# A change to a kernel

A Trainium2 kernel in raw Bass. Each change is traced through the code before it is run; then its result is given, and at the end why.

## The inputs

From the reference program:

~~~python
D_MODEL = 1024
BATCH = 1
SEQ = 512
DEPTH = 2
HEAD_DIM = 64
A_Q_HEADS = 8
A_KV_HEADS = 2
WINDOW = 128
ROPE_DIM = HEAD_DIM // 4
ROPE_THETA = 500000.0
B_HEADS = 4
B_DK = 64
B_DV = 64
C_HEADS = 4
C_DK = 64
C_DV = 64
CONV_WIDTH = 4
CHUNK = 64
D_FF = -(-8 * D_MODEL // (3 * 256)) * 256
D_MIX = A_Q_HEADS * HEAD_DIM + B_HEADS * B_DV + C_HEADS * C_DV
C_CONV_CH = C_HEADS * (2 * C_DK + C_DV)
IN_SIZES = (A_Q_HEADS * HEAD_DIM, A_KV_HEADS * HEAD_DIM, A_KV_HEADS * HEAD_DIM,
            B_HEADS * B_DK, B_HEADS * B_DK, B_HEADS * B_DV, B_HEADS * B_DV,
            C_CONV_CH, C_HEADS * C_DV, C_HEADS, C_HEADS)
D_IN = sum(IN_SIZES)
NORM_EPS = 1e-6
GRID_W = 64
CTX_LEN = 256
A_HEADS = 8
A_HEAD_DIM = 64
ROPE_THETA_2 = 10000.0
Q_BLOCK = 128
B_HEAD_DIM = 128
B_CHUNK = 128
B_CONV = 3
POOL_WINDOWS = (2, 4, 8, 16)
POOL_GROUP = D_MODEL // 4
N_EXPERTS = 16
EC_FACTOR = 2
D_EXPERT = 1024
A_Q = A_HEADS * A_HEAD_DIM
A_KV = A_KV_HEADS * A_HEAD_DIM
def setup_inputs(seed=0):
    out = dict(first_inputs(seed))
    for name, value in second_inputs(seed + 1).items():
        if name != "x":
            out[name + "_2"] = value
    return out
def setup_inputs(seed=0):
    import zlib
    import numpy as np
    out = dict(_drawn_inputs(seed))
    spreads = {}
    factors = {'attn_q_norm': 8.0,
     'attn_k_norm': 8.0,
     'attn_sinks': 8.0,
     'hgrn_out_norm': 5.556,
     'gdn_out_norm': 7.043,
     'ctx_2': 3.091,
     'g_norm1_2': 8.0,
     'g_norm2_2': 6.673,
     'g_qnorm_2': 8.0,
     'g_knorm_2': 8.0,
     'g_hnorm_2': 8.0,
     'g_final_2': 2.965}
    for name, (base, spread) in spreads.items():
        noise = np.random.default_rng([zlib.crc32(name.encode()), seed]).standard_normal(out[name].shape)
        drawn = base * np.exp(spread * noise) if base else spread * noise
        out[name] = __import__('jax').numpy.asarray(drawn.astype(out[name].dtype))
    for name, factor in factors.items():
        out[name] = (out[name] * factor).astype(out[name].dtype)
    return out
~~~

## The kernel

This version passes the check below. Parts that the changes do not touch are left out, as marked.

~~~python
from contextlib import ExitStack
import numpy as np
import concourse.bass as bass
from concourse import mybir
ALU = mybir.AluOpType
ACT = mybir.ActivationFunctionType
F32 = mybir.dt.float32
I32 = mybir.dt.int32
F32R = mybir.dt.float32r
AX = mybir.AxisListType
P = 128
D = 1024
KB = D // P
T = 512
NT = T // P
TC = 256
NC = TC // P
FF = 2816
FB = FF // P
E = 16
CAP = 2 * T // E
EPS = 1e-6
RING = 8
PANEL = 2048
H1 = 4
LEVELS = (64, 32, 16, 8, 4, 2, 1)
NEG = -1e30
POOLS = (2, 4, 8, 16)
CTX_BLOCKS = (4, 5, 10, 11, 12, 13, 14, 15, 16, 17, 22)
M_BACK = (1, 0, 5, 4, 3, 2)
PROJ_PANELS = ((14, 15), (20, 21), (16, 17), (12, 13), (18, 19), (8, 9), (0, 1), (2, 3), (4, 5), (22,), (6, 7), (10, 11))
PROJ_ORDER = sum(PROJ_PANELS, ())
CONV_AT = {PROJ_ORDER.index(14 + b): b for b in range(6)}
PROJ_GATES = (20, 21, 12, 13)
HEADS_AT = 10
HEAD_BLOCKS = (14, 15, 0, 1, 2, 3, 4, 16, 17)
PANEL_ENDS = {PROJ_ORDER.index(blocks[-1]): s for s, blocks in enumerate(PROJ_PANELS)}
PAD = 8
# ... lines 39 to 46 stand in the diff
    row, col = i[:, None], i[None, :]
    c = {}
    c["ident"] = row == col
    c["ones"] = np.ones((P, P))
    c["halves"] = row // 64 == col // 64
    for g in range(2):
        c[f"dup{g}"] = row == g * 64 + col % 64
    c["upto"] = row <= col
    c["below"] = row < col
    c["from"] = row >= col
    rope = np.zeros((P, P))
    axial = np.zeros((P, P))
    for m in range(P):
        base, d = m // 64 * 64, m % 64
        if d < 8:
            rope[base + d + 8, m] = -1
        elif d < 16:
            rope[base + d - 8, m] = 1
        if d % 32 < 16:
            axial[m + 16, m] = -1
        else:
            axial[m - 16, m] = 1
    c["rot_rope"] = rope
    c["rot_axial"] = axial
    c["iota"] = np.broadcast_to(1 + np.arange(CAP)[None, :], (P, CAP))
    d = i % 64
    half = 8
    freq = np.zeros(P)
    inv = (np.float32(500000.0) ** (-np.arange(half, dtype=np.float32) * np.float32(2.0) / np.float32(16))).astype(np.float32)
    freq[d < 16] = inv[d[d < 16] % 8]
    c["freq"] = freq[:, None]
    first = {}
    for s in LEVELS:
        first[f"level{s}"] = (row // (2 * s) == col // (2 * s)) & (row % (2 * s) < s) & (col % (2 * s) >= s)
    first["resets"] = np.broadcast_to((np.arange(T) % P != 0)[None, :], (P, T))
    kj = np.arange(2 * P)[None, :]
    delta = row + P - kj
    ok = (delta >= 0) & (delta < P)
    first["band"] = np.where(ok, 0.0, NEG)
    first["band0"] = np.where(ok & (kj >= P), 0.0, NEG)
# ... lines 87 to 100 left out
def packed(tables):
    at, n = {}, 0
    for name, a in tables.items():
        at[name] = (n, n + a.shape[1])
        n += a.shape[1]
    return np.ascontiguousarray(np.concatenate([np.asarray(a, np.float32) for a in tables.values()], 1)), at
# ... lines 107 to 112 left out
def parameters(a):
    t = {}
    for l in range(2):
# ... lines 116 to 130 left out
        t[f"router{l}"] = np.asarray(a["w_router_2"][l]).reshape(KB, P, E).transpose(1, 0, 2).reshape(P, KB * E)
# ... lines 132 to 144 left out
        self.weights, self.layer, self.v, self.cond, self.to = weights, layer, v, cond, to
# ... lines 146 to 162 left out
SIGNALS = {
    "x_in": "DMA: x has landed", "const_in": "DMA: constants, parameters, tables, positions",
# ... lines 165 to 188 left out
    "b_z": "VectorE: clamped logits", "b_ez": "ScalarE: exp(-z)", "b_f": "VectorE: forget gates", "b_lf": "ScalarE: their logs",
# ... lines 190 to 197 left out
    "g_gates": "TensorE: the gates by tokens", "g_gates_sb": "ScalarE: in SBUF, exp(-b), exp(a_log)",
# ... lines 199 to 213 left out
    "ctx_in": "DMA: the context and the layer's tables", "pool_in": "DMA: the pooling tables",
    "lin_c": "TensorE: a block of the context's projection", "proj_c": "ScalarE: in SBUF",
    "m_gates": "TensorE: gates by tokens", "m_raw": "ScalarE: in SBUF", "m_tok": "TensorE: a tile of v or k by tokens",
    "m_tok_sb": "ScalarE: in SBUF", "m_sp": "VectorE: gates with bias", "m_ln": "ScalarE: log(1 + exp(-|f|))",
    "m_lf": "VectorE: log forget gates", "m_b": "TensorE: their sums", "m_b_sb": "ScalarE: in SBUF",
    "m_a": "VectorE: input gates less the sums", "m_rows": "TensorE: a step's row of them, on all partitions",
# ... lines 220 to 227 left out
    "r_tok": "TensorE: h by tokens, half a tile", "r_tok_sb": "ScalarE: in SBUF", "r_aff": "VectorE: affinities",
    "r_affT": "TensorE: turned", "r_affT_sb": "ScalarE: in SBUF", "r_thr": "VectorE: each expert's 64th largest",
    "r_thr_rows": "TensorE: on all partitions", "r_thr_sb": "ScalarE: in SBUF", "r_marks": "VectorE: marks to be counted",
    "r_count": "TensorE: their running counts", "r_slots": "TensorE: affinities of a slot's token",
    "r_gates": "VectorE: a slot's gate", "selT": "TensorE: a tile's selection, turned", "selT_sb": "ScalarE: in SBUF", "x_sel": "TensorE: a pair's tokens", "x_sel_sb": "ScalarE: in SBUF",
    "e_gate": "TensorE: a pair's gates", "e_up": "TensorE: its ups", "e_exp": "ScalarE: silu(gate)",
    "e_act": "VectorE: silu(gate) up", "aT": "TensorE: turned", "aT_sb": "ScalarE: in SBUF",
    "e_down": "TensorE: a pair's output", "y_sb": "ScalarE: gated, upper halves", "y_lo": "VectorE: lower halves", "pooled": "VectorE: a pooled group",
}
TAKES = {
# ... lines 238 to 246 left out
    "m_state": "b_state", "krep_pad": "b_kd", "r_slots": "b_score",
}
def build(nc, args, out, par):
    a = args
    general, first_t, even_t, pool_t = (packed(t)[1] for t in constants())
    with ExitStack() as ctx:
# ... lines 253 to 262 left out
        proj_all, work, small = (plain[n] for n in ("proj", "work", "small"))
        proj = proj_all[:, :].rearrange("p (k t) -> p k t", k=23)
        ps = ctx.enter_context(nc.psum_tensor("ps", [P, 8, 512], F32))
        sem = {name: ctx.enter_context(nc.semaphore(name)) for name in SIGNALS if name not in TAKES}
        sem |= {name: sem[other] for name, other in TAKES.items()}
        slot_in = [ctx.enter_context(nc.semaphore(f"slot_in{r}")) for r in range(RING + len(SPARE))]
# ... lines 269 to 275 left out
        def cut(buffer, start, size, **shape):
            v = buffer[:, start:start + size]
            if not shape:
                return v
            names_ = " ".join(shape)
            return v.rearrange(f"p ({names_}) -> p {names_}", **shape)
# ... lines 282 to 286 left out
        creps = [cut(mixflat, at, KB * 32, k=KB, r=32) for at in (3072, 3328)]
        mod_rows = cut(mixflat, 3584, 512, b=2, n=256)
        creps_late, mod_rows_late = cut(proj_all, 10240, KB * 32, k=KB, r=32), cut(proj_all, 10496, 512, b=2, n=256)
        hflat = h.rearrange("p k t -> p (k t)")
        ones, ident, halves = const("ones"), const("ident"), const("halves")
        def two(buffer, at):
            return cut(buffer, at, 2 * T, b=2, t=T)
        def four(buffer, at):
            return cut(buffer, at, 4 * T, h=4, t=T)
        hbuf = h.rearrange("p k t -> p (k t)")
        sq, rstd = two(work, 1024), two(work, 2048)
        sq_mix, sq_proj, sq_work = (cut(v, at, KB * T, k=KB, t=T) for v, at in ((proj_all, 4096), (proj_all, 0), (work, 0)))
# ... lines 299 to 313 left out
        b_near, b_far = (cut(work, at, 1024, s=2, g=8, t=64) for at in (1024, 2048))
        b_mask, b_left = cut(proj_all, 0, 7 * 64, n=7, t=64), cut(proj_all, 1024, 1024, s=2, g=8, t=64)
# ... lines 316 to 318 left out
        g_Xc, g_Y = cut(proj_all, 2048, 1024, g=16, t=64), four(work, 4096)
        g_Yq = g_Y.rearrange("p h (c u t) -> p (h c) u t", u=2, t=64)
        g_vt, g_kdt = cut(proj_all, 4096, 1024, c=4, f=256), cut(proj_all, 5120, 1024, c=4, f=256)
        g_kb = two(proj_all, 9216)
        g_qk, g_L = four(hbuf, 0), four(hbuf, 2048)
        g_al = (cut(proj_all, 3072, 1024, g=16, t=64), cut(hbuf, 2048, 1024, g=16, t=64))
        g_eg = two(proj_all, 1024)
        g_s = cut(work, 7168, 256, b=2, e=P)
        g_rhs, g_vnew, g_stmp = work[:, 7424:7680], work[:, 6144:6400], cut(work, 6400, 256, b=2, e=P)
        g_g, g_beta, g_gt, g_tot, g_kdf, g_last = (stats[:, 64 + 16 * i:80 + 16 * i] for i in range(6))
        g_sp = stats[:, 160:224]
        x_ctx = cut(proj_all, 0, 2048, k=KB, t=TC)
        hc_lo, hc_hi = cut(work, 0, 2048, k=KB, t=TC), cut(work, 2048, 2048, k=KB, t=TC)
        block_hi = [cut(work, at, 1024, k=KB, n=P) for at in (4096, 5120)]
        e_sq, e_rstd, c_sq = two(proj_all, 14 * T), two(proj_all, 16 * T), cut(proj_all, 10 * T, 2048, k=KB, t=TC)
        c_rstd = cut(proj_all, 18 * T, T, b=2, t=TC)
        e_dst, c_dst = two(proj_all, 16 * T), cut(proj_all, 2 * T, T, b=2, t=TC)
        e_in_sq, e_in_rstd = e_dst, two(proj_all, 14 * T)
        def ctx_proj(i):
            if 2 <= i < 8:
                return work[:, 6144 + (i - 2) * TC:6144 + (i - 1) * TC]
            if i in (1, 10):
                return {1: proj_all[:, 22 * T:22 * T + TC], 10: proj_all[:, 5 * T:5 * T + TC]}[i]
            at = even_t["mask_b"][1] + {0: 0, 8: 1, 9: 2}[i] * TC
            return stage_tables[:, at:at + TC]
        e_krep, e_vtok = cut(hbuf, 0, 1536, g=2, t=768), cut(hbuf, 1536, 768, j=6, f=P)
        e_prob, e_probT = cut(work, 0, 1536, i=2, k=768), cut(work, 1536, 1536, i=2, j=6, q=P)
        e_den = stats[:, 64:96]
        m_kt, m_vt = cut(hbuf, 0, 3072, j=6, f=T), cut(work, 0, 3072, j=6, f=T)
        m_wT, m_z = cut(hbuf, 3072, 1024, i=8, t=P), cut(work, 3072, 1024, i=8, e=P)
        m_h = cut(work, 4096, 2048, j=4, f=T)
        m_wt_raw, m_kw, m_tmp = (cut(proj_all, 1024 * i, 1024, i=8, t=P) for i in range(3))
        m_raw = stats[:, 336:432]
        m_ig, m_lf, m_b, m_a, m_tot = (cut(stats, 96 + 48 * i, 48, d=2, n=24) for i in range(5))
        (m_n, m_prev, m_M, m_end, m_neg, m_wi, m_floor, m_ws, m_dec, m_rs, m_rm, m_am, m_u, m_v) = (
            stats[:, 336 + 8 * i:344 + 8 * i] for i in range(14))
        r_aff, r_gt, r_eq, r_sel, r_slot, r_tmp = (cut(stats, 64 * i, 64, n=4, e=E) for i in range(6))
        r_top, r_need, r_max, r_thr = stats[:, 384:392], stats[:, 392:408], stats[:, 408:412], stats[:, 412:428]
        r_affT, r_thr_rows, r_raw = two(work, 6144), work[:, 7168:7296], work[:, 7296:7424]
# ... lines 358 to 364 stand in the diff
        out_home = {}
        def by_columns(w, n, width=256, halve=False, homes=()):
            for n0 in range(0, n, width):
                n1 = min(n0 + width, n)
                if homes:
                    out_home[len(halved)] = homes[n0 // width]
                if halve:
                    halved.append(len(panels))
                panels.append((w[:, n0:n1].rearrange("(k p) n -> p k n", p=P), KB, n1 - n0))
        def by_rows(w, rows_, half):
            for k0 in range(0, rows_, 4):
                k1 = min(k0 + 4, rows_)
                v = w[k0 * P:k1 * P, half * 512:half * 512 + 512]
                halved.append(len(panels))
                panels.append((v.rearrange("(k p) n -> p k n", p=P), k1 - k0, 512))
        even_blocks = []
        def modulation_panels(plan):
            for vec in plan:
                for j in range(4):
                    v = a[vec.weights][vec.layer][2 * j * P:(2 * j + 2) * P, vec.v * D:(vec.v + 1) * D]
                    panels.append((v.rearrange("(k p) n -> p k n", p=P), 2, D))
        modulation_panels(PLANS["start"])
        for l in range(2):
            for blocks in PROJ_PANELS:
                by_columns(a["w_in"][l][:, blocks[0] * P:min(blocks[-1] * P + P, 2824)], min(len(blocks) * P, 2824 - blocks[0] * P),
                           halve=True)
            modulation_panels(PLANS[f"layer{l}"])
            by_columns(a["w_out"][l], D, halve=True, homes=OUT_HOMES)
            for j in range(0, FF, 256):
                by_columns(a["w_gate"][l][:, j:j + 256], 256, halve=True)
                by_columns(a["w_up"][l][:, j:j + 256], 256, halve=True)
            for half in range(2):
                by_rows(a["w_down"][l], FB, half)
        expert_start = []
        def expert_panels(l):
            expert_start.append(len(panels))
            for e in range(0, E, 2):
                for w in ("w_exp_gate", "w_exp_up", "w_exp_down"):
                    for j in range(4):
                        for s in range(2):
                            if e == E - 2 and w == "w_exp_down":
# ... lines 406 to 409 left out
                            panels.append((v.rearrange("(k p) n -> p k n", p=P), 2, D))
# ... lines 411 to 419 left out
        by_columns(a["w_out_even"][0], D, halve=True, homes=OUT_HOMES)
        expert_panels(0)
        by_columns(a["w_in_odd"][0], D, halve=True)
# ... lines 423 to 425 left out
        last, uses = [None] * (RING + len(SPARE)), [0] * (RING + len(SPARE))
        for n in range(len(panels)):
            layers = [l for l in range(2) if 8 <= n - expert_start[l] < 12 * E]
            open_ = list(range(RING))
            for l in layers:
                pair_ = (n - expert_start[l]) // 24
                open_ += [RING + i for i, (_, _, until) in enumerate(SPARE) if pair_ <= until]
                for i in range(RING, RING + len(SPARE)):
# ... lines 434 to 441 left out
        def slot(n):
            _, k, width = panels[n]
            if seat[n] >= RING:
                where, start, _ = SPARE[seat[n] - RING]
                if where == "act":
                    whole = proj_all[:, start:start + width]
                    return bass.AP(tensor=whole.tensor, offset=whole.offset, ap=[whole.ap[0], [2048, k], [1, width]])
                return cut({"y": proj_all, "h": hflat, "gates": work, "tables": stage_tables}[where], start, k * width, k=k, n=width)
# ... lines 450 to 452 left out
        panel_hi = [cut(work, at, PANEL) for at in (5120, 1024)]
        def panel_high(s):
            _, k, width = panels[halved[s]]
            if s in out_home:
                where, start = out_home[s]
                return cut(proj_all if where == "proj" else work, start, k * width, k=k, n=width)
# ... lines 459 to 461 left out
        def ff_high(k):
            if 4 <= k < 20:
                return (mix if k < 12 else h)[:, (k - 4) % 8, :]
            at = {0: 4096, 1: 4608, 2: 0, 3: 512, 20: 3072, 21: 3584}[k]
            return work[:, at:at + T]
        def even_block(s):
            n, at, width = even_blocks[s]
            return slot(n)[:, :, at:at + width], block_hi[s % 2][:, :, 0:width]
# ... lines 470 to 485 left out
        def _(sp):
            for n, (src, k, width) in enumerate(panels):
                if follows[n] is not None:
                    sp.wait_ge(sem["panel_used"], follows[n] + 1)
                elif seat[n] >= RING:
                    l = int(n >= expert_start[1])
                    where = SPARE[seat[n] - RING][0]
                    if where == "h":
                        sp.wait_ge(sem["r_tok_sb"], 8 * (l + 1))
                    elif where == "gates":
# ... lines 496 to 502 left out
        def _(pe):
            due = Due(sem)
            at, free, splits = [0], [0], [0]
            def mm(o, lhsT, rhs, start, stop, signal=None, **kw):
                i = pe.matmul(o, lhsT, rhs, start=start, stop=stop, **kw)
                if signal:
                    i.then_inc(sem[signal], 1)
                elif free[0]:
                    i.then_inc(sem["panel_used"], free[0])
                    free[0] = 0
# ... lines 513 to 520 left out
            def panel():
                n = at[0]
                at[0] += 1
# ... lines 524 to 577 left out
            def project_halved(blocks, rhs, tail=0, signal="lin", used="proj"):
                width_ = blocks + (tail > 0)
                for m in range(width_):
# ... lines 581 to 587 left out
                    s = slice(m % 2 * P, m % 2 * P + width)
# ... lines 589 to 595 left out
            def project_in():
# ... lines 597 to 605 left out
                for i, b in enumerate(PROJ_ORDER):
# ... lines 607 to 614 left out
                    s = slice(at_ * P, at_ * P + width)
# ... lines 616 to 633 left out
            def project_out(gated):
                def block(m, w, ks):
                    s = slice(m % 2 * P, m % 2 * P + P)
# ... lines 637 to 680 left out
            def windows(l):
# ... lines 682 to 691 left out
                def scores(hd):
                    q = slice(hd % 2 * 64, hd % 2 * 64 + 64)
# ... lines 694 to 737 left out
            def hgrn(l):
                chunk_turns(proj[:, 10:12, :], 2, 4, "b_v")
                for n in range(len(LEVELS) + 1):
# ... lines 741 to 748 left out
                    for pair in range(2):
                        for c in range(NT):
                            for j in range(1 if n == 1 else 2):
                                lo = c * P + 64 * j
                                at = lo + 64 if n == 1 else lo
                                for s in range(2):
                                    r = slice(s * 64, s * 64 + 64)
                                    last = pair == s == 1 and c == NT - 1 and (n == 1 or j)
                                    mm(ps[64 * j:64 * j + 64, n % 2 * 2 + s, pair * 256 + c * 64:pair * 256 + c * 64 + 64],
                                       k[r, pair, lo:lo + 64], q[r, pair, at:at + 64], True, True,
# ... lines 759 to 770 left out
                for c in range(NT):
                    pe.wait_ge(*due("b_state"))
                    for b in range(2):
                        for s in range(2):
                            r = slice(s * 64, s * 64 + 64)
                            for at, scores in ((c * P, b_left), (c * P + 64, b_near)):
                                mm(ps[r, b, at:at + 64], b_s[:, b, r], b_e[:, b, at:at + 64], True, False)
                                mm(ps[r, b, at:at + 64], b_vt[:, c, b * P + s * 64:b * P + s * 64 + 64],
# ... lines 779 to 784 left out
            def delta(l):
# ... lines 786 to 806 left out
                for n in range(2):
                    if n == 0:
                        pe.wait_ge(*due("g_kb"))
                    for hd in range(H1):
                        r = slice(hd % 2 * 64, hd % 2 * 64 + 64)
# ... lines 812 to 822 left out
                lower, upper = slice(0, 64), slice(64, P)
# ... lines 824 to 866 left out
                for c in range(NT):
                    cs = slice(c * P, c * P + P)
# ... lines 869 to 876 left out
                    for b in range(2):
                        for s in range(2):
                            r = slice(s * 64, s * 64 + 64)
# ... lines 880 to 890 left out
            def swiglu():
# ... lines 892 to 904 left out
                for half in range(2):
                    if half:
                        pe.wait_ge(*due("ff", 2))
                    for k0 in range(0, FB, 4):
# ... lines 909 to 911 left out
                        for k in range(k0, min(k0 + 4, FB)):
                            if half == 0:
                                pe.wait_ge(*due("lo"))
                            for m in range(4):
                                s = slice(m * P, m * P + P)
# ... lines 917 to 986 left out
            def attention():
# ... lines 988 to 997 left out
                def scores(i):
                    hd, n = unit(i)
                    r = slice(hd % 2 * 64, hd % 2 * 64 + 64)
# ... lines 1001 to 1113 left out
                vector(5, 0)
                mod_turn(5, 0)
                pe.wait_ge(*due("m_h"))
                due("mod_ready")
                for hd in range(4):
                    for j in range(4):
                        turn(ps[:, 2 + hd, j * P:j * P + P], m_h[:, j, hd * P:hd * P + P], "m_hT" if j == 3 else None)
            def experts(l):
                router = par[f"router{l}"][0]
                for k in range(KB):
                    pe.wait_ge(*due("h"))
                    for n in range(NT):
                        mm(ps[32 * n:32 * n + 32, 0, 0:P], params[:, router + k * E:router + k * E + 32],
                           h[:, k, n * P:n * P + P], k == 0, k == KB - 1, "r_logits" if n == NT - 1 and k == KB - 1 else None)
                pe.wait_ge(*due("r_raw_sb"))
                turn(ps[:, 1, 0:P], r_raw, "r_turned")
                pe.wait_ge(*due("r_aff"))
                for n in range(NT):
                    turn(ps[0:E, 1, n * P:n * P + P], r_aff[:, n, :], "r_affT" if n == NT - 1 else None)
                for n in range(NT):
                    for half in range(2):
                        if n:
                            pe.wait_ge(*due("r_tok_sb"))
                        for j in range(4):
                            k = half * 4 + j
                            turn(ps[:, 4 + half, j * P:j * P + P], h[:, k, n * P:n * P + P], "r_tok" if j == 3 else None)
                due("r_tok_sb", 2)
                pe.wait_ge(*due("r_thr"))
                turn(ps[:, 2, 0:E], r_thr_rows[0:E, :], "r_thr_rows", E)
                for marks in (r_eq, r_sel):
                    pe.wait_ge(*due("r_marks"))
                    mm(ps[:, 3, 0:64], const("upto"), marks.rearrange("p n e -> p (n e)"), True, False)
                    for n in range(1, NT):
                        mm(ps[:, 3, n * E:64], ones, marks.rearrange("p n e -> p (n e)")[:, 0:64 - n * E], False,
                           marks is r_sel and n == NT - 1, "r_count" if marks is r_sel and n == NT - 1 else None)
                    if marks is r_eq:
                        mm(ps[:, 3, 0:64].rearrange("p (n e) -> p n e", n=4), ones,
                           r_need.unsqueeze(1).to_broadcast([P, 4, E]), False, True, "r_count")
                def turn_selection(n, bank):
# ... lines 1153 to 1163 stand in the diff
                            mm(ps[:, 6 + m // 4, m % 4 * P:m % 4 * P + P], h_tok[:, n, m * P:m * P + P],
                               sel[:, n, p * P:p * P + P], n == 0, n == NT - 1,
                               "x_sel" if m % 4 == 3 and n == NT - 1 else None)
                def pair(banks, lhs, signal, arriving=(), source=None):
                    for j in range(4):
                        if j in arriving:
                            pe.wait_ge(*due(source))
                        w = [panel(), panel()]
                        for kk in range(2):
                            k = 2 * j + kk
                            for half in range(2):
                                for e in range(2):
                                    s = slice(e * 64, e * 64 + 64)
# ... lines 1177 to 1182 stand in the diff
                        pe.wait_ge(*due("down_x", filled[bank] + 1 - added[0]))
                        added[0] = filled[bank] + 1
                def combine(pairs, m, bank):
                    claim(bank)
                    for p in pairs:
                        s = slice(m * P, m * P + P)
                        mm(ps[:, bank, :], rounded(y_hi[:, p % 4, s]), rounded(selT[:, p, :]), p == pairs[0], False)
                        mm(ps[:, bank, :], rounded(y_lo[:, p % 4, s]), rounded(selT[:, p, :]), False, p == pairs[-1],
                           "down" if p == pairs[-1] else None)
                    filled[bank] = combined[0]
# ... lines 1193 to 1203 stand in the diff
                        turn_selection(gate_tiles[p][0], 6)
                    sources, blocks = combining.get(p, ((), ()))
                    for m in blocks[:2]:
# ... lines 1207 to 1218 stand in the diff
                        gather(p + 1)
# ... lines 1220 to 1227 stand in the diff
                        pe.wait_ge(*due("selT_sb"))
                    if p < 7:
                        pair(4, e_actT, "e_down", (0, 2), "aT_sb")
                for half in range(2):
                    for j in range(2):
                        if half == 0:
                            pe.wait_ge(*due("aT_sb"))
                        if half and j:
                            pe.wait_ge(*due("y_lo"))
                            for m in range(4):
                                combine(last_pairs, m, m)
                        w = [panel(), panel()]
                        for k in range(4 * j, 4 * j + 4):
                            for e in range(2):
                                s = slice(e * 64, e * 64 + 64)
                                mm(ps[s, 4 + half, :], e_actT[:, k, s], w[e][:, k % 4, :],
                                   k == 0, k == KB - 1, "e_down" if k == KB - 1 and e else None)
                        free[0] += 2
                pe.wait_ge(*due("y_lo"))
                for m in range(4, KB):
                    combine(last_pairs, m, m)
                square_sums(sq_work, 0)
                due("down_x", combined[0] - added[0])
            def pooling():
                w = panel()
                for g in range(4):
                    pe.wait_ge(*due("pooled"))
                    for m in range(2):
                        for k in range(2):
                            mm(ps[:, 2 * g + m, :], w[:, 2 * g + k, m * P:m * P + P], proj[:, 8 + 2 * g + k, :],
                               k == 0, k == 1, "down" if k else None)
                free[0] += 1
                square_sums(sq_proj, 0)
            def layer(l):
                due("h", KB)
                project_in()
                barrier()
                windows(l)
                barrier()
                hgrn(l)
                barrier()
                delta(l)
                barrier()
                project_out(True)
# ... lines 1272 to 1308 left out
        def _(act):
# ... lines 1310 to 1315 left out
            def to(signal, ins):
                ins.then_inc(sem[signal], 1)
# ... lines 1318 to 1373 left out
            def root(bank):
                act.wait_ge(*due("sq_sum", KB))
                link(f(rstd[:, 1, :], ps[:, bank, :], ACT.Ln, scale=1.0 / D, bias=EPS))
# ... lines 1377 to 1497 left out
            def delta(l):
# ... lines 1499 to 1516 left out
                for s in range(2):
                    r = slice(64 * s, 64 * s + 64)
# ... lines 1519 to 1522 left out
                for hd in range(H1):
                    r = slice(hd % 2 * 64, hd % 2 * 64 + 64)
# ... lines 1525 to 1538 left out
                def copy_half(signal, v, half, rows=slice(0, P)):
# ... lines 1540 to 1547 left out
                for half in range(2):
                    copy_half("g_x", g_Xc, half, slice(64, P))
# ... lines 1550 to 1595 left out
            def norms_even():
                def root_of(sums, r, tmp):
                    link(f(tmp, sums, ACT.Ln, scale=1.0 / D, bias=EPS))
# ... lines 1599 to 1727 left out
                        to("m_exp", f(m_wt_raw, m_wt_raw, ACT.Exp))
                        act.wait_ge(*due("m_wT"))
                        to("m_wT_sb", f(m_wT, ps[:, 0:2, :].rearrange("p b (i t) -> p (b i) t", i=4), ACT.Copy))
                row_out(5, 0)
                act.wait_ge(*due("m_ss"))
                link(f(stats[:, 16:32], stats[:, 0:16], ACT.Ln, scale=1.0 / P, bias=EPS))
                to("m_rs", f(stats[:, 16:32], stats[:, 16:32], ACT.Exp, scale=-0.5))
                split_panel()
                split_mix(0, 4)
            def experts(l):
                act.wait_ge(*due("r_logits"))
                to("r_raw_sb", f(r_raw, ps[:, 0, 0:P], ACT.Copy))
                act.wait_ge(*due("r_sub"))
                to("r_exp", f(r_aff, r_aff, ACT.Exp))
                act.preload_act_table_set("silu_and_others")
                act.wait_ge(*due("r_affT"))
                to("r_affT_sb", f(r_affT[0:E, 0, :], ps[0:E, 1, :], ACT.Copy))
                for i in range(8):
                    n, half = i // 2, i % 2
                    act.wait_ge(*due("r_tok"))
                    to("r_tok_sb", f(h_tok[:, n, half * 512:half * 512 + 512], ps[:, 4 + half, :], ACT.Copy))
                act.wait_ge(*due("r_thr_rows"))
                to("r_thr_sb", f(r_thr, ps[:, 2, 0:E], ACT.Copy))
                def selected():
                    for half in range(2):
                        act.wait_ge(*due("x_sel"))
                        to("x_sel_sb", f(x_sel[:, 4 * half:4 * half + 4, :],
                                         ps[:, 6 + half, :].rearrange("p (i c) -> p i c", i=4), ACT.Copy))
                selected()
                for p in range(8):
                    act.wait_ge(*due("e_gate"))
                    to("e_exp", f(e_tmp, ps[:, 0:2, :].rearrange("p b f -> p (b f)"), ACT.Silu))
                    for n, bank in zip(gate_tiles.get(p, ()), (6, 4)):
                        act.wait_ge(*due("selT"))
                        to("selT_sb", f(rounded(selT[:, :, n * P:n * P + P]),
                                        ps[:, bank:bank + 2, :].rearrange("p b (i t) -> p (b i) t", i=4), ACT.Copy))
                    if p < 7:
                        selected()
                    for half in range(2):
# ... lines 1767 to 1774 stand in the diff
                                     scale=r_gates[:, p:p + 1]))
                for half in range(2):
                    act.wait_ge(*due("e_down"))
                    to("y_sb", f(rounded(y_hi[:, 3, half * 512:half * 512 + 512]), ps[:, 4 + half, :], ACT.Copy,
                                 scale=r_gates[:, 7:8]))
                act.preload_act_table_set("natural_log_exp_and_others")
                due("down_x", sum(len(blocks) for _, blocks in combining.values()))
                squares(sq_work, "down_x")
            def layer(l):
                if l:
                    act.dma_start(positions, a["positions"].partition_broadcast(P)).then_inc(sem["pos_in"], 16)
                root(4)
                norm(h, coef[:, 0, :], mod[:, 0, 0, :], mix)
                split_panel()
                project_in()
                barrier()
                windows(l)
                barrier()
                hgrn()
                barrier()
                delta(l)
                barrier()
                gate_out()
                barrier()
                root(6)
                norm(h, coef[:, 1, :], mod[:, 0, 3, :], mix)
                split_panel()
                swiglu(l)
                barrier()
            act.dma_start(stage_tables[:, 0:first_t["band0"][1]], a["first"]).then_inc(sem["const_in"], 16)
            act.dma_start(positions, a["positions"].partition_broadcast(P)).then_inc(sem["const_in"], 16)
            act.wait_ge(sem["const_in"], 64)
            act.wait_ge(*due("lb"))
            to("lb_exp", f(stats[:, 232:234], stats[:, 232:234], ACT.Exp))
            conditions("start")
            act.wait_ge(sem["x_in"], 16)
            squares(sq_proj)
            for i in range(2):
                mod_row(i)
# ... lines 1814 to 1854 left out
        def _(dve):
# ... lines 1856 to 1858 left out
            def to(signal, ins):
                ins.then_inc(sem[signal], 1)
# ... lines 1861 to 1866 left out
            def conditions(name):
# ... lines 1868 to 1871 left out
                at = 0
                for g, cols in enumerate(groups):
                    for w, col in enumerate(cols):
                        link(tt(cond[:, at, :], cond[:, at, :], param(col), ALU.mult))
                        i = dve.tensor_copy(reps[g][:, :, 32 * w // len(cols):32 * (w + 1) // len(cols)],
                                            cond[:, at, :].unsqueeze(2).to_broadcast([P, KB, 32 // len(cols)]))
                        at += 1
                to("cond", i)
            def mod_column(plan, n, late=False):
                vec = plan[n]
                dve.wait_ge(*due("mod_tr"))
                at = (6 + n % 2, 256) if late else (2 + n % 2, 0)
                turned = ps[:, at[0], at[1]:at[1] + 256].rearrange("p (j r) -> p j r", j=2)
# ... lines 1885 to 1985 left out
            def gated_out(b, at, gain, gate, rstd_):
                m = mix[:, at + b, :]
# ... lines 1988 to 2112 left out
            def delta(l):
# ... lines 2114 to 2142 left out
                for hd in range(H1):
                    r = slice(hd % 2 * 64, hd % 2 * 64 + 64)
# ... lines 2145 to 2151 left out
                def eight_of(half):
                    return slice(8 * half, 8 * half + 8)
# ... lines 2154 to 2379 left out
            def mlstm():
# ... lines 2381 to 2404 left out
                for step in range(6):
# ... lines 2406 to 2422 left out
                    for d in range(2):
                        s = slice(4 * d, 4 * d + 4)
# ... lines 2425 to 2435 left out
                    if step < 5:
                        dve.wait_ge(*due("m_ws"))
                        for d in range(2):
                            s = slice(4 * d, 4 * d + 4)
# ... lines 2440 to 2469 left out
                sqr = cut(proj_all, 0, 2048, j=4, f=T)
# ... lines 2471 to 2484 left out
            def experts(gate, l):
                logits = ps[:, 1, 0:P].rearrange("p (n e) -> p n e", n=4)[:, :, 0:E]
                def rows16(v):
                    return v.unsqueeze(2).to_broadcast([P, 4, E])
                dve.wait_ge(*due("r_turned"))
                link(dve.tensor_reduce(r_max, logits, AX.X, ALU.max))
                to("r_sub", tt(r_aff, logits, rows16(r_max), ALU.subtract))
                dve.wait_ge(*due("r_exp"))
                link(dve.tensor_reduce(r_max, r_aff, AX.X, ALU.add))
                link(dve.reciprocal(r_max, r_max))
                to("r_aff", tt(r_aff, r_aff, rows16(r_max), ALU.mult))
                dve.wait_ge(*due("r_aff"))
                dve.wait_ge(*due("r_affT_sb"))
                for i in range(CAP // 8):
                    src, dst = r_affT[0:E, i % 2, :], r_affT[0:E, (i + 1) % 2, :]
                    link(dve.max(r_top[0:E, :], src))
                    if i < CAP // 8 - 1:
                        link(dve.match_replace(dst, r_top[0:E, :], src, -1.0))
                to("r_thr", dve.tensor_copy(r_thr_rows[0:E, :], r_top[0:E, 7:8].to_broadcast([E, P])))
                dve.wait_ge(*due("r_thr_sb"))
                def each(v):
                    return v.unsqueeze(1).to_broadcast([P, 4, E])
                link(tt(r_gt, r_aff, each(r_thr), ALU.is_gt))
                link(tt(r_eq, r_aff, each(r_thr), ALU.is_equal))
                to("r_marks", dve.tensor_reduce(r_need, r_gt.rearrange("p n e -> p e n"), AX.X, ALU.add))
                dve.wait_ge(*due("r_marks"))
                dve.wait_ge(*due("r_count"))
                counts = ps[:, 3, 0:64].rearrange("p (n e) -> p n e", n=4)
                link(stt(out=r_tmp, in0=counts, scalar=float(CAP), in1=r_eq, op0=ALU.is_le, op1=ALU.mult))
                to("r_marks", tt(r_sel, r_tmp, r_gt, ALU.add))
                dve.wait_ge(*due("r_marks"))
                dve.wait_ge(*due("r_count"))
                link(tt(r_slot, counts, r_sel, ALU.mult))
                def choose(lo, hi):
                    e = hi - lo
                    for n in range(NT):
                        s = sel[:, n, lo * CAP:hi * CAP].rearrange("p (e c) -> p e c", e=e)
                        i = tt(s, const("iota").unsqueeze(1).to_broadcast([P, e, CAP]),
                               r_slot[:, n, lo:hi].unsqueeze(2).to_broadcast([P, e, CAP]), ALU.is_equal)
                    to("r_marks", i)
                choose(0, 2)
                choose(2, E)
                dve.wait_ge(*due("r_marks", 2))
                def lower_output(p, banks, s):
                    dve.wait_ge(*due("y_sb"))
# ... lines 2530 to 2542 stand in the diff
                        add(gate, m, 6 + m % 2, "down", "down_x")
# ... lines 2544 to 2549 stand in the diff
                        add(gate, m, 2 + m % 2, "down", "down_x")
                dve.wait_ge(*due("r_gates"))
                for half in range(2):
                    lower_output(7, slice(4 + half, 5 + half), slice(half * 512, half * 512 + 512))
                    for m in range(4 * half, 4 * half + 4):
                        add(gate, m, m, "down", "down_x")
            def pooling():
                pad = cut(work, 0, 8 * (T + 2 * PAD), i=8, t=T + 2 * PAD)
                link(dve.memset(pad, 0.0))
                for g, w in enumerate(POOLS):
                    u = proj[:, 2 * g:2 * g + 2, :]
                    s, o = pad[:, 0:2, :], pad[:, 2:4, :]
                    link(dve.tensor_copy(s[:, :, PAD:PAD + T], u))
                    size = 1
                    while size < w:
                        n = T + 2 * PAD - size
                        link(tt(o[:, :, 0:n], s[:, :, 0:n], s[:, :, size:size + n], ALU.add))
                        s, o = o, s
                        size *= 2
                    lo = PAD - w // 2
                    c = table(pool_t, f"count{w}").unsqueeze(1).to_broadcast([P, 2, T])
                    m = proj[:, 8 + 2 * g:10 + 2 * g, :]
                    link(tt(m, s[:, :, lo:lo + T], c, ALU.mult))
                    to("pooled", tt(m, m, u, ALU.subtract))
                    dve.wait_ge(*due("pooled"))
                    if g < 3:
                        link(dve.memset(pad[:, 0:4, :], 0.0))
            def layer(l):
                norm(h, mix)
                lower_panels()
                project_in(l)
                barrier()
                windows(l)
                barrier()
                hgrn(l)
                barrier()
                delta(l)
                barrier()
                project_out(mod[:, 0, 2, :], l)
# ... lines 2589 to 2648 left out
def kernel(**inputs):
# ... lines 2650 to 2656 left out
    out = nc.dram_tensor("out", (D, T), F32, kind="ExternalOutput").ap()
# ... lines 2658 to 2660 left out
~~~

## The check

Each version is built for the chip and then run in the instruction-level simulator with its race detector on. The run must end, and the outputs must be finite and agree with the reference within bounds. A version can fail by a data race, a semaphore race, a deadlock, NaN or inf, wrong values, a read of memory that it has not written, or a refusal by the build. The simulator fills memory that was never written with NaN and refuses most reads of bytes that still belong to an earlier tile.

## Change 1, to the kernel above

~~~diff
--- before.py
+++ after.py
@@ -39,8 +39,7 @@
 EVEN_PANELS = ((6, 7), (8, 9), (10, 11), (12, 13), (18, 19), (20, 21), (22,), (0, 1), (2, 3), (4, 5), (14, 15), (16, 17))
 EVEN_ORDER = sum(EVEN_PANELS, ())
 EVEN_HEADS = 13
-SPARE = (("y", 2048, 2), ("y", 6144, 2), ("y", 0, 0), ("y", 4096, 0), ("act", 8192, 0), ("h", 0, 0), ("h", 2048, 0),
-         ("gates", 5120, 0), ("tables", 0, 7))
+SPARE = (("y", 0, 0), ("y", 2048, 1), ("y", 4096, 2), ("y", 6144, 3), ("tables", 0, 7), ("h", 0, 0), ("h", 2048, 0))
 OUT_HOMES = (("work", 0), ("work", 2048), ("proj", 0), ("proj", 2048))
 def constants():
     i = np.arange(P)
@@ -358,7 +357,7 @@
         h_tok, sel = cut(mixflat, 0, 4096, n=4, f=D), cut(work, 0, 4096, n=4, c=D)
         x_sel, e_act = cut(work, 4096, 1024, k=KB, c=P), work[:, 5120:6144]
         selT, r_gates = cut(hbuf, 0, 4096, i=8, t=T), stats[:, 428:436]
-        y_hi, y_lo = (cut(proj_all, at, 4096, i=4, d=D) for at in (0, 4096))
+        y_hi, y_lo = (cut(proj_all, 0, 8192, i=4, u=2, d=D)[:, :, u, :] for u in range(2))
         e_actT, e_tmp = cut(proj_all, 8192, 1024, k=KB, c=P), proj_all[:, 9216:10240]
         panels = []
         halved = []
@@ -1153,11 +1152,6 @@
                     for p in range(8):
                         turn(ps[:, bank + p // 4, p % 4 * P:p % 4 * P + P], sel[:, n, p * P:p * P + P],
                              "selT" if p == 7 else None)
-                def slot_gates():
-                    for p in range(8):
-                        for n in range(NT):
-                            mm(ps[:, 6, p * E:p * E + E], sel[:, n, p * P:p * P + P], r_aff[:, n, :],
-                               n == 0, n == NT - 1, "r_slots" if p == 7 and n == NT - 1 else None)
                 def gather(p):
                     for m in range(KB):
                         for n in range(NT):
@@ -1177,6 +1171,10 @@
                                     mm(ps[s, banks + half, :], lhs[:, k, s], w[e][:, kk, half * 512:half * 512 + 512],
                                        k == 0, k == KB - 1, signal if k == KB - 1 and half and e else None)
                         free[0] += 2
+                def slot_gates(p):
+                    for n in range(NT):
+                        mm(ps[:, 3, 0:E], sel[:, n, p * P:p * P + P], r_aff[:, n, :], n == 0, n == NT - 1,
+                           "r_slots" if n == NT - 1 else None)
                 combined, added, filled = [0], [0], {}
                 def claim(bank):
                     if filled.get(bank, -1) >= added[0]:
@@ -1193,11 +1191,10 @@
                     combined[0] += 1
                 pe.wait_ge(*due("r_marks"))
                 gather(0)
+                pe.wait_ge(*due("r_marks"))
+                slot_gates(0)
                 for p in range(8):
                     pair(0, x_sel, "e_gate", (0, 2), "x_sel_sb")
-                    if p == 0:
-                        pe.wait_ge(*due("r_marks"))
-                        slot_gates()
                     if p:
                         pe.wait_ge(*due("y_lo"))
                     if p in gate_tiles:
@@ -1207,12 +1204,12 @@
                         combine(sources, m, 6 + m % 2)
                     for bank in (2, 3):
                         claim(bank)
+                    if p == 0:
+                        pe.wait_ge(*due("r_gates"))
                     pair(2, x_sel, "e_up")
                     if p in gate_tiles:
                         turn_selection(gate_tiles[p][1], 4)
                         pe.wait_ge(*due("selT_sb"))
-                    if p == 0:
-                        pe.wait_ge(*due("r_gates"))
                     if p < 7:
                         for bank in (6, 7):
                             claim(bank)
@@ -1220,8 +1217,12 @@
                     for m in blocks[2:-2]:
                         combine(sources, m, 6 + m % 2)
                     pe.wait_ge(*due("e_act"))
+                    if p < 7:
+                        slot_gates(p + 1)
                     for k in range(KB):
                         turn(ps[:, k // 4, k % 4 * P:k % 4 * P + P], e_act[:, k * P:k * P + P], "aT" if k % 4 == 3 else None)
+                    if p < 7:
+                        pe.wait_ge(*due("r_gates"))
                     for m in blocks[-2:]:
                         combine(sources, m, 2 + m % 2)
                     if p in gate_tiles:
@@ -1767,8 +1768,7 @@
                         act.wait_ge(*due("aT"))
                         to("aT_sb", f(e_actT[:, 4 * half:4 * half + 4, :],
                                       ps[:, half, :].rearrange("p (i c) -> p i c", i=4), ACT.Copy))
-                    if p == 0:
-                        act.wait_ge(*due("r_gates"))
+                    act.wait_ge(*due("r_gates"))
                     if p < 7:
                         act.wait_ge(*due("e_down"))
                         to("y_sb", f(rounded(y_hi[:, p % 4, :]), ps[:, 4:6, :].rearrange("p b f -> p (b f)"), ACT.Copy,
@@ -2530,13 +2530,15 @@
                     to("y_lo", stt(out=rounded(y_lo[:, p % 4, s]), in0=ps[:, banks, :].rearrange("p b f -> p (b f)"),
                                    scalar=r_gates[:, p:p + 1], in1=rounded(y_hi[:, p % 4, s]),
                                    op0=ALU.mult, op1=ALU.subtract))
+                def slot_gates(p):
+                    dve.wait_ge(*due("r_slots"))
+                    for r, e in ((slice(0, 64), 2 * p), (slice(64, P), 2 * p + 1)):
+                        i = dve.tensor_copy(r_gates[r, p:p + 1], ps[r, 3, e:e + 1])
+                    to("r_gates", i)
+                slot_gates(0)
                 for p in range(8):
-                    if p == 0:
-                        dve.wait_ge(*due("r_slots"))
-                        for r, own in ((slice(0, 64), 0), (slice(64, P), 1)):
-                            i = dve.tensor_copy(r_gates[r, :], ps[r, 6, own:own + 127:18])
-                        to("r_gates", i)
-                    else:
+                    if p:
+                        dve.wait_ge(*due("r_gates"))
                         lower_output(p - 1, slice(4, 6), slice(0, D))
                     blocks = combining.get(p, ((), ()))[1]
                     for m in blocks[:2]:
@@ -2544,6 +2546,8 @@
                     dve.wait_ge(*due("e_exp"))
                     dve.wait_ge(*due("e_up"))
                     to("e_act", tt(e_act, e_tmp, ps[:, 2:4, :].rearrange("p b f -> p (b f)"), ALU.mult))
+                    if p < 7:
+                        slot_gates(p + 1)
                     for m in blocks[2:-2]:
                         add(gate, m, 6 + m % 2, "down", "down_x")
                     for m in blocks[-2:]:
~~~

### Trace

1. The hunks, in order.
 - `SPARE`: nine seats become seven. "y" sits at 0, 2048, 4096, 6144 with limits 0, 1, 2, 3; "act" and "gates" go.
 - `y_hi`/`y_lo`: interleaved in proj_all 0..8192.
 - The all-pairs `slot_gates` (bank 6) goes; a per-pair one writes `ps[:, 3, 0:E]`.
 - TensorE: `slot_gates(0)` follows `gather(0)`, with the `r_marks` wait; the `r_gates` wait moves before `pair(2, ...)` for p = 0; `slot_gates(p + 1)` follows the `e_act` wait, with an `r_gates` wait after the aT turns.
 - ScalarE: `r_gates` is awaited on every p.
 - VectorE: one copy pair per p, one `r_gates` increment each, and waits before `lower_output`.

2. Seats against y tiles. The view `i=4, u=2, d=D` puts `y_hi[:, i]` at 2048i..2048i+1024 and `y_lo[:, i]` at 2048i+1024..2048i+2048. The seat at 2048i takes panels of pairs up to i. Could pair 1's down panel at 2048 be overwritten by `y_hi[:, 1]`? ScalarE writes that after `due("e_down")`, which the last matmul of `pair(4, ...)` increments, with k = 7, half = 1, e = 1. All of pair 1's panels are read by then, since matmuls complete in program order. `y_lo[:, 1]` comes later still. For i = 0: `y_lo[:, 0]` is in 1024..2048, seat limit 0, written after pair 0. For i = 3 the seat serves through pair 3 and y lands after e_down(3). At p = 4, slot 0 is reused, beyond every limit there. The seats stay inside 0..8192, which the former "y" seats also covered in full. The seat assignment and the first-use wait for "y" are left out; in the printed part nothing is seen to break.

3. Values of the gates. The removed copy read column `own + 18p`, that is 16p + 2p + own. The new copies read `2 * p` and `2 * p + 1` of a 16-column block, on partitions 0..63 and 64..127. For p = 0 these are 0 and 1; p = 3, 6 and 7; p = 7, 14 and 15, the last within E = 16. The same expert is picked. The output `r_gates[r, p:p+1]` is [64, 1] in SBUF and the input is fp32 PSUM; VectorE may read PSUM, so the operands are legal.

4. First use of bank 3. It held the counts, read by `tt(r_slot, counts, ...)`. `r_marks` is incremented by the reduction (1), r_sel (2), choose(0, 2) (3), choose(2, E) (4). TensorE waits 1 and 2 for the marks, 3 before `gather(0)`, 4 before `slot_gates(0)`. The counts are read before increment 3 and all of sel is written by 4, so both bank and operand are ready. VectorE needs no pair of TensorE to reach 4, so moving the wait earlier makes no cycle.

5. Bank 3 within a pair. At p = 0, `pair(0, ...)` fills banks 0 and 1, then TensorE waits `r_gates` = 1 before banks 2 and 3 are refilled. For p = 3, `e_act` reads banks 2:4; TensorE waits for it and only then issues `slot_gates(4)`. The `start` on n = 0 clears the bits of bank 3; is a sum open there? `claim(3)` ran before pair(2), so earlier combined output was added, and the e_up group is closed and read. Next, the turns use banks 0 and 1; the following writer of bank 3 is `combine(..., 2 + m % 2)` or the next e_up, both behind the new `r_gates` wait. By the Trainium skill's PSUM page, two engines on one bank and quadrant at once is an error, and these waits separate them. p = 7 adds nothing.

6. Semaphore counts per call of experts. `r_gates`: VectorE increments 1 + 7 = 8. TensorE waits once at p = 0 and once for p = 0..6: 8. ScalarE waits once for each p: 8. VectorE waits at p = 1..7, then in the retained line before the last halves: 8. `r_slots`: TensorE 8, VectorE 8. So the second call begins level on every engine. Values: ScalarE at p waits for p + 1, and column p is the (p + 1)th increment. VectorE at p = 1 waits 1 and uses column 0; its last wait is 8 for column 7. The increment hangs on the second copy; VectorE is a strict FIFO by the Trainium skill, so the first half lies ahead of it.

7. Is there a cycle over `blocks[2:-2]`? TensorE combines those before `slot_gates(p + 1)`, while VectorE now adds them after its own `slot_gates(p + 1)`. With eight blocks at p < 7, m = 4 would claim bank 6 and wait for the addition of m = 2, behind `r_slots`, which TensorE has not reached. `combining` is left out. However, at p < 7 `gather(p + 1)` fills banks 6 and 7 directly before that loop, and `combine` has no `x_sel_sb` wait; a nonempty middle would overwrite what ScalarE still reads, in the kernel that passes as well. The middle is therefore empty for p < 7, and at p = 7 there is no slot_gates. The cycle does not arise.

8. Other cycles. For p = 3: TensorE's claims of 6 and 7 need additions of `blocks[:2]`, which VectorE does before `e_act`. VectorE then waits `r_slots`, which needs only `e_act`. TensorE's `r_gates` wait needs only those copies. ScalarE's aT copies precede its `r_gates` wait, whose count was met in the previous pair. The removed wait before `gather(1)` guarded bank 6, which holds no gates now.

9. Longer lifetimes. `slot_gates(7)` at p = 6 reads sel (work 0..4096) and `r_aff` (stats 0..64). `gather(7)` reads sel in the same pair; `squares(sq_work, ...)` comes after ScalarE's last y_sb. The printed experts code writes no stats 0..64 in the loop. `mm` without a signal may carry `panel_used`, on a later matmul, so the release stays after the reads.

10. The riskiest access is `slot_gates(p + 1)` on bank 3 between e_up and the combined output; the `e_act` wait in front and the `r_gates` wait behind close it. Counts balance, columns agree, and y seats expire in time. What remains is the unprinted seat and combining code. The forecast is that the version passes.

Verdict before the run: it passes the check (chance of passing: 86 in 100).

### Result

The version passed the check. It also gave the right result on a Trainium2 chip.

## Why change 1 passed

A near version failed with a data race:

~~~text
PsumBankConflict: PSUM bank conflict (core 0): PE WRITE(ps) and the earlier DVE READ(ps) both use PSUM bank 4, partitions 0-31, and nothing orders them: the earlier instruction is DVE instruction #1363 and engine PE is only synchronized with DVE instructions through #1362.
Prior Instruction I-20996 : DVE TensorCopy wait:S[b_score]>=22 out=[dt.float32@small_set+620:[[640, 64], [1, 1]]] in=[dt.float32@ps_set+2048:[[4096, 64], [1, 1]]] 
[cut]
~~~

From that version to this one (the hunks that bear on the fault; one other is left out):

~~~diff
--- before.py
+++ after.py
@@ -1159,7 +1159,4 @@
                                sel[:, n, p * P:p * P + P], n == 0, n == NT - 1,
                                "x_sel" if m % 4 == 3 and n == NT - 1 else None)
-                    for n in range(NT):
-                        mm(ps[:, 4, 0:E], sel[:, n, p * P:p * P + P], r_aff[:, n, :], n == 0, n == NT - 1,
-                           "r_slots" if n == NT - 1 else None)
                 def pair(banks, lhs, signal, arriving=(), source=None):
                     for j in range(4):
@@ -1175,4 +1172,8 @@
                                        k == 0, k == KB - 1, signal if k == KB - 1 and half and e else None)
                         free[0] += 2
+                def slot_gates(p):
+                    for n in range(NT):
+                        mm(ps[:, 3, 0:E], sel[:, n, p * P:p * P + P], r_aff[:, n, :], n == 0, n == NT - 1,
+                           "r_slots" if n == NT - 1 else None)
                 combined, added, filled = [0], [0], {}
                 def claim(bank):
@@ -1204,4 +1205,6 @@
                     for bank in (2, 3):
                         claim(bank)
+                    if p == 0:
+                        pe.wait_ge(*due("r_gates"))
                     pair(2, x_sel, "e_up")
                     if p in gate_tiles:
@@ -1215,6 +1218,10 @@
                         combine(sources, m, 6 + m % 2)
                     pe.wait_ge(*due("e_act"))
+                    if p < 7:
+                        slot_gates(p + 1)
                     for k in range(KB):
                         turn(ps[:, k // 4, k % 4 * P:k % 4 * P + P], e_act[:, k * P:k * P + P], "aT" if k % 4 == 3 else None)
+                    if p < 7:
+                        pe.wait_ge(*due("r_gates"))
                     for m in blocks[-2:]:
                         combine(sources, m, 2 + m % 2)
@@ -1222,5 +1229,4 @@
                         pe.wait_ge(*due("selT_sb"))
                     if p < 7:
-                        pe.wait_ge(*due("r_gates", 2 if p == 0 else 1))
                         pair(4, e_actT, "e_down", (0, 2), "aT_sb")
                 for half in range(2):
@@ -2528,5 +2534,5 @@
                     dve.wait_ge(*due("r_slots"))
                     for r, e in ((slice(0, 64), 2 * p), (slice(64, P), 2 * p + 1)):
-                        i = dve.tensor_copy(r_gates[r, p:p + 1], ps[r, 4, e:e + 1])
+                        i = dve.tensor_copy(r_gates[r, p:p + 1], ps[r, 3, e:e + 1])
                     to("r_gates", i)
                 slot_gates(0)
~~~

The riskiest spot is the small gate product, because it borrows a PSUM bank that larger outputs use and VectorE reads it back. In the passing version it sits in bank 3. At p = 0, `pe.wait_ge(*due("r_gates"))` stands before `pair(2, x_sel, "e_up")`, which refills that bank. Later products follow the `e_act` wait, so banks 2 and 3 have been read, and an `r_gates` wait stands before `combine(sources, m, 2 + m % 2)`.

The near version put the product in bank 4, inside `gather`. TensorE's only `r_gates` wait there, two counts at p = 0, stood before `pair(4, ...)`. Bank 4 is written earlier than that: by `gather(1)`, and by `turn_selection(gate_tiles[p][1], 4)` if 0 is in `gate_tiles`. The message names VectorE copy #1363, reading bank 4 at column 0. That is `slot_gates(0)`, first half. It says TensorE was synchronized only through #1362, likely the last `choose`. Which TensorE write hit is not printed; `gather(1)` is the likely one.

The rule that two engines may not use one bank and quadrant unordered is in the Trainium skill's PSUM page and in the message.

The trace in hindsight. The forecast was right. Step 5 decided it, with step 4 for the first use: bank 3 is refilled only behind an `r_gates` wait. Recounted: `r_gates` rises 1 + 7 = 8; TensorE waits 1 + 7, ScalarE 8, VectorE 7 + 1. `r_marks` reaches 4, and the four y seats fill 0..8192. Step 2 rests on left-out seat code and step 7 on the unprinted `combining`, inferred from the passing kernel. The pass settles both doubts for this schedule: no y seat was overwritten and no cycle arose.

To carry over. When a small product is moved to a borrowed PSUM bank, list every later write of that bank in issue order and check that the wait for its reader stands before the first of them, the first trip included.
